# Moving three elementwise steps of the FFN (T1 differences, the q1 − q6 difference, activation low parts) from the Vector engine to GpSimd

A Trainium2 kernel in raw Bass, reviewed for correctness before it was run.

## The reference

~~~python
import math
import jax, jax.numpy as jnp
from jax import lax
import numpy as np
D_MODEL = 1024
BATCH = 1
SEQ = 512
DEPTH = 1
CHUNK = 64
Q_BLOCK = 128
D_MIX = D_MODEL
N_DIFF_HEADS = 4
DIFF_HEAD_DIM = 64
DIFF_V_DIM = 2 * DIFF_HEAD_DIM
D_ATTN = N_DIFF_HEADS * DIFF_V_DIM
D_RNN = D_MIX - D_ATTN
N_RNN_BLOCKS = 8
RNN_BLOCK = D_RNN // N_RNN_BLOCKS
CONV_WIDTH = 4
RG_C = 8.0
ROPE_THETA = 500000.0
ROPE_DIM = DIFF_HEAD_DIM // 4
D_FF = 2816
D_IN_PROJ = 3 * D_ATTN + 2 * D_RNN
EPS = 1e-6
NEG_INF = -1e30
kernel_name = "hybrid_diffattn_rglru_macaron"
def rms_norm(x, g):
    xf = x.astype(jnp.float32)
    y = xf * lax.rsqrt(jnp.mean(xf * xf, axis=-1, keepdims=True) + EPS)
    return (y * g.astype(jnp.float32)).astype(x.dtype)
def swiglu_ffn(h, w_in, w_out):
    gu = h @ w_in
    g, u = jnp.split(gu, 2, axis=-1)
    return (jax.nn.silu(g) * u) @ w_out
def rope_tables(positions):
    inv_freq = ROPE_THETA ** (-jnp.arange(0, ROPE_DIM, 2, dtype=jnp.float32) / ROPE_DIM)
    ang = positions.astype(jnp.float32)[..., None] * inv_freq
    return jnp.cos(ang)[:, :, None, None, :], jnp.sin(ang)[:, :, None, None, :]
def apply_partial_rope(x, cos, sin):
    xf = x.astype(jnp.float32)
    half = ROPE_DIM // 2
    x1, x2, rest = xf[..., :half], xf[..., half:ROPE_DIM], xf[..., ROPE_DIM:]
    out = jnp.concatenate([x1 * cos - x2 * sin, x2 * cos + x1 * sin, rest], axis=-1)
    return out.astype(x.dtype)
def diff_attention(q, k, v, cos, sin, q_norm, k_norm, lam, subln_norm, lambda_init):
    B, S, _ = q.shape
    q = q.reshape(B, S, N_DIFF_HEADS, 2, DIFF_HEAD_DIM)
    k = k.reshape(B, S, N_DIFF_HEADS, 2, DIFF_HEAD_DIM)
    v = v.reshape(B, S, N_DIFF_HEADS, DIFF_V_DIM)
    q = apply_partial_rope(rms_norm(q, q_norm), cos, sin)
    k = apply_partial_rope(rms_norm(k, k_norm), cos, sin)
    scale = DIFF_HEAD_DIM ** -0.5
    q = q.transpose(0, 2, 3, 1, 4) * scale
    k = k.transpose(0, 2, 3, 1, 4)
    v = v.transpose(0, 2, 1, 3)
    outs = []
    for blk in range(S // Q_BLOCK):
        q0 = blk * Q_BLOCK
        q1 = q0 + Q_BLOCK
        s = jnp.einsum('bhmqd,bhmkd->bhmqk', q[:, :, :, q0:q1], k[:, :, :, :q1]).astype(jnp.float32)
        q_chunk = (q0 + jnp.arange(Q_BLOCK)) // CHUNK
        k_chunk = jnp.arange(q1) // CHUNK
        mask = k_chunk[None, :] <= q_chunk[:, None]
        s = jnp.where(mask, s, NEG_INF)
        p = jax.nn.softmax(s, axis=-1)
        a = p[:, :, 0] - lam * p[:, :, 1]
        outs.append(jnp.einsum('bhqk,bhkd->bhqd', a.astype(v.dtype), v[:, :, :q1]))
    o = jnp.concatenate(outs, axis=2)
    o = rms_norm(o, subln_norm) * (1.0 - lambda_init)
    return o.transpose(0, 2, 1, 3).reshape(B, S, D_ATTN)
def _linear_combine(e1, e2):
    a1, b1 = e1
    a2, b2 = e2
    return a1 * a2, a2 * b1 + b2
def rg_lru_branch(xr, gate, conv_w, conv_b, w_a, b_a, w_x, b_x, a_param):
    B, S, _ = xr.shape
    xc = lax.conv_general_dilated(
        xr, conv_w[:, None, :], window_strides=(1,), padding=[(CONV_WIDTH - 1, 0)],
        dimension_numbers=('NWC', 'WIO', 'NWC'), feature_group_count=D_RNN) + conv_b
    xb = xc.reshape(B, S, N_RNN_BLOCKS, RNN_BLOCK)
    r = jax.nn.sigmoid((jnp.einsum('bsnc,ncd->bsnd', xb, w_a).reshape(B, S, D_RNN) + b_a).astype(jnp.float32))
    i = jax.nn.sigmoid((jnp.einsum('bsnc,ncd->bsnd', xb, w_x).reshape(B, S, D_RNN) + b_x).astype(jnp.float32))
    log_a = -RG_C * r * jax.nn.softplus(-a_param.astype(jnp.float32))
    a = jnp.exp(log_a)
    mult = jnp.sqrt(-jnp.expm1(2.0 * log_a))
    b = mult * i * xc.astype(jnp.float32)
    _, h = lax.associative_scan(_linear_combine, (a, b), axis=1)
    y = h * jax.nn.gelu(gate.astype(jnp.float32), approximate=True)
    return y.astype(xr.dtype)
def setup_inputs(seed: int = 0) -> dict:
    key = jax.random.key(seed)
    ks = jax.random.split(key, 26)
    f32 = jnp.float32
    def nrm(k, shape, scale):
        return jax.random.normal(k, shape, f32) * scale
    def gain(k, shape):
        return 1.0 + 0.05 * jax.random.normal(k, shape, f32)
    x = jax.random.normal(ks[0], (BATCH, SEQ, D_MODEL), f32)
    start = jax.random.randint(ks[1], (BATCH, 1), 0, 8 * SEQ, dtype=jnp.int32)
    positions = start + jnp.arange(SEQ, dtype=jnp.int32)[None, :]
    a_init = jax.random.uniform(ks[21], (DEPTH, D_RNN), f32, 0.9, 0.999)
    return {
        "x": x,
        "positions": positions,
        "ffn1_norm": gain(ks[2], (DEPTH, D_MODEL)),
        "ffn1_w_in": nrm(ks[3], (DEPTH, D_MODEL, 2 * D_FF), D_MODEL ** -0.5),
        "ffn1_w_out": nrm(ks[4], (DEPTH, D_FF, D_MODEL), D_FF ** -0.5),
        "mix_norm": gain(ks[5], (DEPTH, D_MODEL)),
        "w_in_proj": nrm(ks[6], (DEPTH, D_MODEL, D_IN_PROJ), D_MODEL ** -0.5),
        "q_norm": gain(ks[7], (DEPTH, DIFF_HEAD_DIM)),
        "k_norm": gain(ks[8], (DEPTH, DIFF_HEAD_DIM)),
        "lambda_q1": nrm(ks[9], (DEPTH, DIFF_HEAD_DIM), 0.1),
        "lambda_k1": nrm(ks[10], (DEPTH, DIFF_HEAD_DIM), 0.1),
        "lambda_q2": nrm(ks[11], (DEPTH, DIFF_HEAD_DIM), 0.1),
        "lambda_k2": nrm(ks[12], (DEPTH, DIFF_HEAD_DIM), 0.1),
        "subln_norm": gain(ks[13], (DEPTH, DIFF_V_DIM)),
        "conv_w": nrm(ks[14], (DEPTH, CONV_WIDTH, D_RNN), CONV_WIDTH ** -0.5),
        "conv_b": nrm(ks[15], (DEPTH, D_RNN), 0.01),
        "rg_w_a": nrm(ks[16], (DEPTH, N_RNN_BLOCKS, RNN_BLOCK, RNN_BLOCK), RNN_BLOCK ** -0.5),
        "rg_b_a": nrm(ks[17], (DEPTH, D_RNN), 0.01),
        "rg_w_x": nrm(ks[18], (DEPTH, N_RNN_BLOCKS, RNN_BLOCK, RNN_BLOCK), RNN_BLOCK ** -0.5),
        "rg_b_x": nrm(ks[19], (DEPTH, D_RNN), 0.01),
        "rg_a_param": jnp.log(a_init) - jnp.log1p(-a_init),
        "w_out_proj": nrm(ks[20], (DEPTH, D_MIX, D_MODEL), D_MIX ** -0.5),
        "ffn2_norm": gain(ks[22], (DEPTH, D_MODEL)),
        "ffn2_w_in": nrm(ks[23], (DEPTH, D_MODEL, 2 * D_FF), D_MODEL ** -0.5),
        "ffn2_w_out": nrm(ks[24], (DEPTH, D_FF, D_MODEL), D_FF ** -0.5),
    }
def reference(x, positions, ffn1_norm, ffn1_w_in, ffn1_w_out, mix_norm, w_in_proj,
              q_norm, k_norm, lambda_q1, lambda_k1, lambda_q2, lambda_k2, subln_norm,
              conv_w, conv_b, rg_w_a, rg_b_a, rg_w_x, rg_b_x, rg_a_param, w_out_proj,
              ffn2_norm, ffn2_w_in, ffn2_w_out):
    cos, sin = rope_tables(positions)
    for l in range(DEPTH):
        lambda_init = 0.8 - 0.6 * math.exp(-0.3 * l)
        x = x + 0.5 * swiglu_ffn(rms_norm(x, ffn1_norm[l]), ffn1_w_in[l], ffn1_w_out[l])
        h = rms_norm(x, mix_norm[l])
        proj = h @ w_in_proj[l]
        q, k, v, xr, gate = jnp.split(
            proj, [D_ATTN, 2 * D_ATTN, 3 * D_ATTN, 3 * D_ATTN + D_RNN], axis=-1)
        lam = (jnp.exp(jnp.sum(lambda_q1[l].astype(jnp.float32) * lambda_k1[l].astype(jnp.float32)))
               - jnp.exp(jnp.sum(lambda_q2[l].astype(jnp.float32) * lambda_k2[l].astype(jnp.float32)))
               + lambda_init)
        y_attn = diff_attention(q, k, v, cos, sin, q_norm[l], k_norm[l], lam,
                                subln_norm[l], lambda_init)
        y_rnn = rg_lru_branch(xr, gate, conv_w[l], conv_b[l], rg_w_a[l], rg_b_a[l],
                              rg_w_x[l], rg_b_x[l], rg_a_param[l])
        x = x + jnp.concatenate([y_attn, y_rnn], axis=-1) @ w_out_proj[l]
        x = x + 0.5 * swiglu_ffn(rms_norm(x, ffn2_norm[l]), ffn2_w_in[l], ffn2_w_out[l])
    return x
_drawn_inputs = setup_inputs
def setup_inputs(seed=0):
    import zlib
    import numpy as np
    out = dict(_drawn_inputs(seed))
    spreads = {}
    factors = {'lambda_q1': 23.188,
     'lambda_k1': 37.001,
     'conv_b': 6.527,
     'rg_b_a': 64.0,
     'rg_b_x': 47.367,
     'ffn2_norm': 3.29,
     'lambda_q2': 8.0,
     'lambda_k2': 8.0}
    for name, (base, spread) in spreads.items():
        noise = np.random.default_rng([zlib.crc32(name.encode()), seed]).standard_normal(out[name].shape)
        drawn = base * np.exp(spread * noise) if base else spread * noise
        out[name] = __import__('jax').numpy.asarray(drawn.astype(out[name].dtype))
    for name, factor in factors.items():
        out[name] = (out[name] * factor).astype(out[name].dtype)
    return out
~~~

## The kernel before

This version passed the check below.

Parts that the change does not touch are left out, as marked.

~~~python
import math
from contextlib import ExitStack
import numpy as np
import concourse.bass as bass
from concourse import mybir
F32 = mybir.dt.float32
F32R = mybir.dt.float32r
BF16 = mybir.dt.bfloat16
I32 = mybir.dt.int32
ALU = mybir.AluOpType
ACT = mybir.ActivationFunctionType
AX = mybir.AxisListType
P = 128
D_MODEL = 1024
SEQ = 512
D_FF = 2816
HEADS = 4
MAP_DIM = 64
V_DIM = 128
D_ATTN = HEADS * V_DIM
D_RNN = D_MODEL - D_ATTN
CONV = 4
ROPE_HALF = MAP_DIM // 8
MAPS = 2 * HEADS
EPS = 1e-6
RG_C = 8.0
LAMBDA_INIT = 0.8 - 0.6 * math.exp(-0.3 * 0)
ROPE_THETA = 500000.0
NEG_INF = -1e30
KT = D_MODEL // P
FT = D_FF // P
TT = SEQ // P
RT = D_RNN // P
GROUP = (10, 12)
FIRST_TILE = (0, GROUP[0])
PLAIN = (4, 4)
SLOT = KT * 2 * P
IN_COLS = KT * 2 * P
BLOCK = (KT // 2) * P
A_COLS = 3 * BLOCK
OUT_COLS = tuple(n * P for n in GROUP)
MIX_COLS = 4 * SEQ
HALF = SEQ // 2
FFN_CHUNKS = FT + 2 * KT
OUT_AT = (GROUP[0], FFN_CHUNKS - KT)
IN_AT = (0, GROUP[0] + KT)
C_IN1 = 0
C_RNN = C_IN1 + FFN_CHUNKS
C_QKV = C_RNN + RT
C_PROJ = C_QKV + 6
C_IN2 = C_PROJ + 4
C_END = C_IN2 + FFN_CHUNKS
C_FFN = (C_IN1, C_IN2)
W_BASE = (0, FT - PLAIN[0])
def kind(c):
    if C_RNN <= c < C_IN2 or c >= C_END:
        return "M" if c < C_END else None
# ... lines 58 to 61 left out
    return "P" if k < PLAIN[f] else "W"
def tile_of(k):
    return k if k < GROUP[0] else k - KT
def wino_of(c):
    f = int(c >= C_IN2)
    return W_BASE[f] + tile_of(c - C_FFN[f]) - PLAIN[f]
# ... lines 68 to 70 left out
COL_CONV = 3 * KT
COL_CB = COL_CONV + CONV * RT
COL_BA, COL_BX, COL_AP = COL_CB + RT, COL_CB + 2 * RT, COL_CB + 3 * RT
COL_SUB = COL_CB + 4 * RT
COLS = COL_SUB + 1
# ... lines 76 to 85 left out
def build(nc, xT, pos, cols_in, rows_in, bd_in, w_in1, w_out1a, w_out1b, w_rnn, w_qkv, w_proj, w_in2, w_out2a, w_out2b, out):
    stack = ExitStack()
    with stack:
        def sb(name, shape, dt=F32):
            return stack.enter_context(nc.sbuf_tensor(name, shape, dt))
        def sem(name):
            return stack.enter_context(nc.semaphore(name))
# ... lines 93 to 113 left out
        ACT_AT, T_LO_AT, T_HI_AT, X_AT, RAW_AT, T_SHIFT = 20, 50, 66, 82, 90, 64
        act_hi = region("act_hi", [P, GROUP[1] * SEQ], F32R, tile_at(ACT_AT))
        act_lo = [region(f"act_lo{g}", [P, GROUP[g] * SEQ], F32R, tile_at(ACT_AT + (14, 12)[g])) for g in range(2)]
        pairbuf = [region(f"pairbuf{b}", [P, 4 * SEQ], F32, tile_at(ACT_AT + (10, 6)[b])) for b in range(2)]
        sums = region("sums", [P, 4 * BLOCK], F32, tile_at(ACT_AT + 24))
        up_s = region("up_s", [P, 2 * SEQ], F32, tile_at(ACT_AT + 28))
        t_lo = region("t_lo", [P, 2 * KT * SEQ], F32R, tile_at(T_LO_AT) + T_SHIFT)
        t_hi = region("t_hi", [P, 2 * KT * SEQ], F32R, tile_at(T_HI_AT) + T_SHIFT)
# ... lines 122 to 127 left out
        XP = SEQ + CONV - 1
# ... lines 129 to 168 left out
        bank = [stack.enter_context(nc.psum_tensor(f"bank{i}", [P, SEQ], F32)) for i in range(8)]
        SUM_BANKS, COL_BANK = (6, 4, 6), 5
        OUT_BANK = 6
        GATE_BANKS = (4, 5)
        AT_BANK, O_BANK = 4, 5
        PROJECT_STEPS = (2, 4, 5, 6, 8, 9, 10, 12, 13, 14)
        x_landed = [sem(f"x_landed{i}") for i in range(KT)]
        params_landed = [sem("cols_landed"), sem("params_landed")]
        bd_landed = sem("bd_landed")
        quarter_landed = [sem(f"quarter_landed{q}") for q in range(3)]
        quarter_high, quarter_low = sem("quarter_high"), sem("quarter_low")
        raw_landed = [sem("raw_landed0"), sem("raw_landed1")]
        high_made = sem("high_made")
        low_made = sem("low_made")
        chunk_used = sem("chunk_used")
        consts_made = sem("consts_made")
        pool_step = sem("pool_step")
        g_done = sem("g_done")
        g_scaled = sem("g_scaled")
        silu_made = sem("silu_made")
        minus_made = sem("minus_made")
        low_landed = [sem("low_landed0"), sem("low_landed1")]
        s13_made, s2_made, s4_made = sem("s13_made"), sem("s2_made"), sem("s4_made")
        s_high, s_low = sem("s_high"), sem("s_low")
        op_done, copied, post, t_made = sem("op_done"), sem("copied"), sem("post"), sem("t_made")
        t_base, t_step, t_sums, t_high, t_low = (sem(n) for n in ("t_base", "t_step", "t_sums", "t_high", "t_low"))
        y_taken = sem("y_taken")
        prod_made = sem("prod_made")
        act_high, act_low = sem("act_high"), sem("act_low")
        x_updated = sem("x_updated")
        sq_made, sq_added = sem("sq_made"), sem("sq_added")
        h_high, h_low = sem("h_high"), sem("h_low")
        sum_done, root_made, rstd_made = sem("sum_done"), sem("root_made"), sem("rstd_made")
        dve_step = sem("dve_step")
        ang_made, sin_made = sem("ang_made"), sem("sin_made")
        lam_dots, lam_exps, sp_in, sp_exp = sem("lam_dots"), sem("lam_exps"), sem("sp_in"), sem("sp_exp")
        col_done, col_made = sem("col_done"), sem("col_made")
        xr_done, xr_taken, gate_taken, xc_made = sem("xr_done"), sem("xr_taken"), sem("gate_taken"), sem("xc_made")
        gates_done, sigm_made = sem("gates_done"), sem("sigm_made")
        decay_made, tanh_made = sem("decay_made"), sem("tanh_made")
        var_made, mult_made, gelu_made, yr_made = sem("var_made"), sem("mult_made"), sem("gelu_made"), sem("yr_made")
        yr_high, yr_low = sem("yr_high"), sem("yr_low")
        qk_done, qk_sq, qk_scaled = sem("qk_done"), sem("qk_sq"), sem("qk_scaled")
        qk_root, qk_made = sem("qk_root"), sem("qk_made")
        v_done, v_made = sem("v_done"), sem("v_made")
        turned, turned_out = sem("turned"), sem("turned_out")
        s_done, negmax_made, exp_made, a_made = sem("s_done"), sem("negmax_made"), sem("exp_made"), sem("a_made")
        aT_done, aT_made, av_done, o_made = sem("aT_done"), sem("aT_made"), sem("av_done"), sem("o_made")
        o_root, o_scaled, oT_done = sem("o_root"), sem("o_scaled"), sem("oT_done")
        ya_high, ya_low = sem("ya_high"), sem("ya_low")
        p_done, p_added = sem("p_done"), sem("p_added")
        stored = sem("stored")
        def tile(t, k, n=SEQ):
            return t[:, bass.ds(k * n, n)]
        def h_tile(t, k):
            return t[:, k // 2 * 4 * SEQ + k % 2 * SEQ:k // 2 * 4 * SEQ + k % 2 * SEQ + SEQ]
        B12, B11, B22, B21, T1, T2, T3, T4 = range(8)
        MOVING = (T2, B11, T1, T3, B21, B22, T4)
        def s_place(op, s):
            at = {1: s * SLOT, 4: s * SLOT + BLOCK, 6: s * SLOT + 2 * BLOCK, 0: A_COLS, 5: SLOT + A_COLS, 2: 0, 3: BLOCK}[op]
            return (ws_hi, ws_lo, at) if op in (2, 3) else (w_hi, w_lo, at)
        def s_parts(op):
            hi, lo, at = s_place(op, 0)
            return hi[:, at:at + BLOCK], lo[:, at:at + BLOCK]
        S_OPS = (0, 2, 3, 5)
        def s_sum(op):
            n = {2: 0, 0: 1, 3: 2, 5: 3}[op]
            return sums[:, n * BLOCK:(n + 1) * BLOCK]
        def raw_block(c, n):
            return raw[:, c % 2 * SLOT + n * BLOCK:c % 2 * SLOT + (n + 1) * BLOCK]
        q_parts = [[region(f"q_part{m}{n}", [P, HALF], F32, tile_at((T_HI_AT, T_LO_AT)[m]) + T_SHIFT + n * 4 * KB2) for n in range(4)] for m in range(2)]
        def q6_copy(c):
            return q_parts[0][c % 2][:, :]
        def q1_copy(c):
            return q_parts[0][2 + c % 2][:, :]
        def q16(c):
            return q_parts[1][c % 2][:, :]
        def q15(c):
            return q_parts[1][2 + c % 2][:, :]
        def t_block(p, n):
            return pairbuf[p % 2][:, n * HALF:(n + 1) * HALF]
        def gain(f, k):
            col = (COL_G1, COL_G2)[f] + k
            return cols[:, col:col + 1]
        def part_bank(c, n):
            return bank[3 * (c % 2) + n][:, 0:HALF]
        PLAIN_BANKS = ((0, 1), (3, 4), (2, 7), (5, 6))
        def plain_bank(f, c, g):
            return bank[PLAIN_BANKS[c - C_FFN[f]][g]][:, :]
        def half(t, c, n):
            return t[:, c % 2 * SEQ + n * HALF:c % 2 * SEQ + (n + 1) * HALF]
        def both(t, c):
            return t[:, c % 2 * SEQ:(c % 2 + 1) * SEQ]
        def USED(c):
# ... lines 263 to 268 left out
        EARLY_SQUARES = 3
        UNITS = [(h, qb) for h in range(HEADS) for qb in range(TT)]
        X_UPDATED = (KT, 2 * KT, 3 * KT, 4 * KT)
        block = stack.enter_context(nc.Block())
        @block.sync
        def _(sp):
            sp.dma_start(cols[:, :], cols_in).then_inc(params_landed[0], 16)
            def load_x(i):
                sp.dma_start(tile(x, i), xT[i]).then_inc(x_landed[i], 16)
            def consumed(c):
                if kind(c) == "W":
                    w = wino_of(c)
                    sp.wait_ge(high_made, 2 * c + 2)
                    sp.wait_ge(s13_made, 2 * w + 2)
# ... lines 283 to 291 left out
            def load_ffn(f, first):
                c = C_FFN[f]
                w_in, w_outs = ((w_in1, (w_out1a, w_out1b)), (w_in2, (w_out2a, w_out2b)))[f]
                for g in range(2):
                    for n in range(GROUP[g]):
                        if (g, n) >= (0, first):
                            load(w_in, FIRST_TILE[g] + n, c + IN_AT[g] + n, IN_COLS)
                    for d in range(KT):
                        if (f, g, d) == (0, 1, 2):
# ... lines 301 to 303 left out
            for q in range(4):
                load_x(2 * q)
                part = slice(q * IN_COLS // 4, (q + 1) * IN_COLS // 4)
                sp.dma_start(raw[:, part], w_in1[0:P, part]).then_inc(quarter_landed[q] if q < 3 else raw_landed[0], 16)
                load_x(2 * q + 1)
# ... lines 309 to 316 left out
            for k in range(KT):
                sp.wait_ge(x_updated, X_UPDATED[3] + k + 1)
                sp.dma_start(out[k], tile(x, k)).then_inc(stored, 16)
            sp.wait_ge(stored, 16 * KT)
        CONSTS_FIRST = 2 + ROPE_HALF + 2
        CONSTS_ALL = CONSTS_FIRST + 2 + 4
        @block.gpsimd
        def _(pool):
            pool.sem_inc(chunk_used, 2)
            pool.sem_inc(y_taken, 2)
            pool.memset(eps[:, :], EPS).then_inc(consts_made, 1)
            pool.memset(ones[:, :], 1.0).then_inc(consts_made, 1)
            freq = np.float32(ROPE_THETA) ** (-np.arange(0, 2 * ROPE_HALF, 2, dtype=np.float32) / np.float32(2 * ROPE_HALF))
            for j in range(ROPE_HALF):
                pool.memset(small[:, 8 + j:9 + j], float(freq[j])).then_inc(consts_made, 1)
            pool.memset(sq_sum[:, :], 0.0).then_inc(consts_made, 1)
            pool.memset(ident[:, :], 0.0).then_inc(pool_step, 1)
            pool.wait_ge(pool_step, 1)
            pool.affine_select(out=ident[:, :], in_=ident[:, :], compare_op=ALU.not_equal, fill=1.0, base=0,
                               pattern=[[-1, P]], channel_multiplier=1).then_inc(consts_made, 1)
            def a_lows(c):
                w = wino_of(c)
                pool.wait_ge(minus_made, w + 1)
                at = c % 2 * SLOT
                pool.dma_start(w_lo[:, at:at + A_COLS].bitcast(F32), raw[:, at:at + A_COLS],
                               accum_op=ALU.add).then_inc(low_landed[c % 2], 16)
            def ffn(f):
                for c in range(C_FFN[f], C_FFN[f] + FFN_CHUNKS):
                    if kind(c) == "W":
                        a_lows(c)
            ffn(0)
            pool.wait_ge(chunk_used, USED(C_RNN - 1))
            pool.wait_ge(x_updated, X_UPDATED[1])
            pool.dma_start(bd[:, :], bd_in).then_inc(bd_landed, 16)
            for t in range(2):
                pool.memset(xrp[:, t * XP:t * XP + CONV - 1], 0.0).then_inc(consts_made, 1)
            pool.memset(mask[:, :], 0.0).then_inc(pool_step, 1)
            pool.wait_ge(pool_step, 2)
            for r in (0, MAP_DIM):
                pool.memset(mask[r:r + 1, 0:64], 1.0).then_inc(consts_made, 1)
                pool.memset(mask[r:r + 1, P:P + 64], NEG_INF).then_inc(consts_made, 1)
            ffn(1)
        @block.scalar
        def _(act):
            tables = [0]
# ... lines 362 to 364 left out
            def highs(c, size):
# ... lines 366 to 368 left out
                for j in range(2):
                    part = slice(slot * SLOT + j * size // 2, slot * SLOT + (j + 1) * size // 2)
                    act.activation(w_hi[:, part], raw[:, part], ACT.Copy).then_inc(high_made, 1)
            def gained(dst, k, gain_col):
# ... lines 373 to 384 left out
            def a_highs(c):
                at = c % 2 * SLOT
                for j in range(2):
                    part = slice(at + j * A_COLS // 2, at + (j + 1) * A_COLS // 2)
                    act.activation(w_hi[:, part], raw[:, part], ACT.Copy).then_inc(high_made, 1)
            def s_highs(c, op, last_user=None):
                w = wino_of(c)
                act.wait_ge(*{2: (s13_made, 2 * w + 1), 0: (s2_made, w + 1), 3: (s13_made, 2 * w + 2), 5: (s4_made, w + 1)}[op])
                if last_user is not None:
# ... lines 394 to 398 left out
            def copies(c, n):
                w = wino_of(c)
                act.wait_ge(op_done, 6 * w + n + 1)
                act.activation((q6_copy, q1_copy)[n](c), part_bank(c, 1 - n), ACT.Copy).then_inc(copied, 1)
            def silu(f, c):
                t = FT * f + tile_of(c - C_FFN[f])
                act.wait_ge(g_scaled, t + 1)
                act.activation(both(gate_s, c), both(gate_s, c), ACT.Silu).then_inc(silu_made, 1)
            def act_highs(f, c):
                n = tile_of(c - C_FFN[f])
                act.wait_ge(prod_made, FT * f + n + 1)
                act.activation(tile(act_hi, n - FIRST_TILE[n >= GROUP[0]]), both(up_s, c), ACT.Copy).then_inc(act_high, 1)
            def t_bases(f, p):
                if p >= 2:
                    act.wait_ge(t_low, KT // 2 * f + p - 1)
                k = 2 * p + 1
                act.activation(t_block(p, B22), x[:, k * SEQ:k * SEQ + HALF], ACT.Copy, scale=gain(f, k)).then_inc(t_base, 1)
            def t_highs(f, p):
                act.wait_ge(t_sums, KT // 2 * f + p + 1)
                at = p * 4 * SEQ + T1 * HALF
                act.activation(t_hi[:, at:at + HALF], t_block(p, T1), ACT.Copy, scale=gain(f, 2 * p))
                act.activation(t_hi[:, at + HALF:at + 4 * HALF], pairbuf[p % 2][:, T2 * HALF:(T4 + 1) * HALF], ACT.Copy).then_inc(t_high, 1)
            def plain_step(f, c):
                k = c - C_FFN[f]
                first_wino = C_FFN[f] + PLAIN[f]
                if k == 0:
                    for p in (0, 1):
# ... lines 426 to 444 left out
                if k == 3:
                    silu(f, c)
                    s_highs(first_wino, 5, c)
            def wino_step(f, c):
                following = kind(c + 1)
                copies(c, 0)
                if following == "W":
                    minus_highs(c + 1)
                else:
                    highs(c + 1, OUT_COLS[c - C_FFN[f] >= IN_AT[1]])
                copies(c, 1)
                if kind(c - 1) != "O":
                    act_highs(f, c - 1)
                if following == "W":
# ... lines 459 to 463 left out
                if following == "O":
                    act_highs(f, c)
            def out_step(f, c):
                g = int(c - C_FFN[f] >= OUT_AT[1])
                d = c - C_FFN[f] - OUT_AT[g]
# ... lines 469 to 486 left out
                if (f, g) == (0, 1):
                    act.wait_ge(x_updated, X_UPDATED[0] + d + 1)
                    if d >= 2:
                        act.wait_ge(sq_added, KT + d - 1)
# ... lines 491 to 521 left out
            for k in range(KT):
                act.wait_ge(x_landed[k], 16)
                gained(h_tile(t_hi, k), k, COL_G1)
                if k % 2 == 0:
# ... lines 526 to 643 left out
            for k in range(KT):
                if k == 4:
                    highs(C_PROJ + 4, IN_COLS)
                act.wait_ge(x_updated, X_UPDATED[1] + k + 1)
                gained(h_tile(t_hi, k), k, COL_G2)
                if k >= 2:
# ... lines 650 to 653 left out
        def _(dve):
# ... lines 655 to 659 left out
            def lows(c, size):
                slot = c % 2
                for j in range(2):
                    part = slice(slot * SLOT + j * size // 2, slot * SLOT + (j + 1) * size // 2)
                    dve.wait_ge(high_made, c * 2 + (j + 1))
                    dve.tensor_tensor(w_lo[:, part], raw[:, part], w_hi[:, part].bitcast(F32), ALU.subtract).then_inc(low_made, 1)
            def add_square(n, s):
                dve.wait_ge(sq_made, n + 1)
                if not (isinstance(n, int) and n == 0):
                    dve.wait_ge(sq_added, n)
                dve.tensor_tensor(sq_sum[:, :], sq_sum[:, :], sq[:, s * SEQ:(s + 1) * SEQ], ALU.add).then_inc(sq_added, 1)
            def gained(lo, hi, k, n, gain_col):
                dve.wait_ge(h_high, n + 1)
                dve.scalar_tensor_tensor(lo, tile(x, k), cols[:, bass.ds(k + gain_col, 1)],
                                         hi.bitcast(F32), ALU.mult, ALU.subtract).then_inc(h_low, 1)
            def reciprocal_root(n):
                dve.wait_ge(root_made, n)
                dve.reciprocal(rstd[:, :], rstd[:, :]).then_inc(rstd_made, 1)
                dve.wait_ge(rstd_made, n)
            def clear_squares():
                link(dve.memset(sq_sum[:, :], 0.0))
            LATER, EARLIER = slice(HALF, SEQ), slice(0, HALF)
            def t_made_of(f, p):
                even, odd = tile(x, 2 * p), tile(x, 2 * p + 1)
                g_even, g_odd = gain(f, 2 * p), gain(f, 2 * p + 1)
                steps = 2 * (KT // 2 * f + p)
                if p >= 2:
                    dve.wait_ge(t_low, KT // 2 * f + p - 1)
                dve.tensor_tensor(t_block(p, T1), even[:, LATER], even[:, EARLIER], ALU.subtract).then_inc(t_step, 1)
                dve.wait_ge(t_base, KT // 2 * f + p + 1)
                dve.scalar_tensor_tensor(t_block(p, T3), even[:, EARLIER], g_even, t_block(p, B22), ALU.mult, ALU.subtract)
                dve.wait_ge(t_step, steps + 1)
                dve.scalar_tensor_tensor(t_block(p, T2), t_block(p, T1), g_even, t_block(p, B22), ALU.mult, ALU.add).then_inc(t_step, 1)
                dve.wait_ge(t_step, steps + 2)
                dve.scalar_tensor_tensor(t_block(p, T4), odd[:, LATER], g_odd, t_block(p, T2), ALU.mult, ALU.subtract).then_inc(t_sums, 1)
            def t_lows(f, p):
                at = p * 4 * SEQ + T1 * HALF
                dve.wait_ge(t_high, KT // 2 * f + p + 1)
                dve.scalar_tensor_tensor(t_lo[:, at:at + HALF], t_block(p, T1), gain(f, 2 * p), t_hi[:, at:at + HALF].bitcast(F32),
                                         ALU.mult, ALU.subtract)
                dve.tensor_tensor(t_lo[:, at + HALF:at + 4 * HALF], pairbuf[p % 2][:, T2 * HALF:(T4 + 1) * HALF],
                                  t_hi[:, at + HALF:at + 4 * HALF].bitcast(F32), ALU.subtract).then_inc(t_low, 1)
            def s123(c):
                w = wino_of(c)
                dve.wait_ge(raw_landed[c % 2], 16 * (c // 2 + 1))
                if w:
                    dve.wait_ge(s_low, 4 * w - 1)
                dve.tensor_tensor(s_sum(2), raw_block(c, 3), raw_block(c, 2), ALU.add).then_inc(s13_made, 1)
                dve.tensor_tensor(s_sum(3), raw_block(c, 0), raw_block(c, 3), ALU.add).then_inc(s13_made, 1)
                dve.wait_ge(s13_made, 2 * w + 1)
                if w:
                    dve.wait_ge(s4_made, w)
                    dve.wait_ge(s_low, 4 * w - 3)
                dve.tensor_tensor(s_sum(0), s_sum(2), raw_block(c, 0), ALU.add).then_inc(s2_made, 1)
            def s4(c):
                w = wino_of(c)
                dve.wait_ge(s2_made, w + 1)
                if w:
                    dve.wait_ge(s_low, 4 * w)
                dve.tensor_tensor(s_sum(5), s_sum(0), raw_block(c, 1), ALU.add).then_inc(s4_made, 1)
            def s_lows(c, op):
                dve.wait_ge(s_high, 4 * wino_of(c) + S_OPS.index(op) + 1)
                hi, lo = s_parts(op)
                dve.tensor_tensor(lo, s_sum(op), hi.bitcast(F32), ALU.subtract).then_inc(s_low, 1)
            def take_q6(c):
                w = wino_of(c)
                dve.wait_ge(copied, 2 * w + 2)
                if w >= 2:
                    dve.wait_ge(post, 5 * w - 6)
                dve.tensor_tensor(q16(c), q1_copy(c), q6_copy(c), ALU.subtract).then_inc(t_made, 1)
            def take_q5(c):
                w = wino_of(c)
                dve.wait_ge(op_done, 6 * w + 3)
                if w >= 2:
                    dve.wait_ge(post, 5 * w - 8)
                dve.tensor_tensor(q15(c), part_bank(c, 2), q1_copy(c), ALU.add).then_inc(post, 1)
            def count_of(c):
                f = int(c >= C_IN2)
                return FT * f + tile_of(c - C_FFN[f])
            def up_earlier(c):
                w = wino_of(c)
                dve.wait_ge(post, 5 * w + 1)
                dve.wait_ge(act_low, count_of(c) - 1)
                dve.wait_ge(op_done, 6 * w + 4)
                dve.tensor_tensor(half(up_s, c, 0), part_bank(c, 1), q15(c), ALU.subtract).then_inc(post, 1)
            def gate_later(c):
                w = wino_of(c)
                dve.wait_ge(op_done, 6 * w + 5)
                dve.wait_ge(prod_made, count_of(c) - 1)
                dve.tensor_tensor(half(gate_s, c, 1), part_bank(c, 0), rstd[:, LATER], ALU.mult).then_inc(post, 1)
            def gate_earlier(c):
                w = wino_of(c)
                dve.wait_ge(t_made, w + 1)
                dve.wait_ge(op_done, 6 * w + 6)
                dve.tensor_tensor(half(gate_s, c, 0), part_bank(c, 2), q16(c), ALU.add).then_inc(post, 1)
                dve.wait_ge(post, 5 * w + 4)
                dve.tensor_tensor(half(gate_s, c, 0), half(gate_s, c, 0), rstd[:, EARLIER], ALU.mult).then_inc(g_scaled, 1)
            def up_later(c):
                dve.wait_ge(chunk_used, USED(c))
                dve.tensor_tensor(half(up_s, c, 1), part_bank(c, 1), q1_copy(c), ALU.subtract).then_inc(post, 1)
            def product(f, c):
                dve.wait_ge(silu_made, FT * f + tile_of(c - C_FFN[f]) + 1)
                if kind(c) == "W":
                    dve.wait_ge(post, 5 * wino_of(c) + 5)
                    up = both(up_s, c)
                else:
                    dve.wait_ge(chunk_used, USED(c))
                    if c - C_FFN[f] >= 2:
                        dve.wait_ge(act_low, FT * f + c - C_FFN[f] - 1)
                    up = plain_bank(f, c, 1)
                dve.tensor_tensor(both(up_s, c), up, both(gate_s, c), ALU.mult).then_inc(prod_made, 1)
            def act_lows(f, c):
                n = tile_of(c - C_FFN[f])
                g = int(n >= GROUP[0])
                dve.wait_ge(act_high, FT * f + n + 1)
                dve.tensor_tensor(tile(act_lo[g], n - FIRST_TILE[g]), both(up_s, c), tile(act_hi, n - FIRST_TILE[g]).bitcast(F32),
                                  ALU.subtract).then_inc(act_low, 1)
            def gate(f, c):
                k = c - C_FFN[f]
                dve.wait_ge(g_done, (0, PLAIN[0])[f] + k + 1)
                if k >= 2:
                    dve.wait_ge(prod_made, FT * f + k - 1)
                dve.tensor_tensor(both(gate_s, c), plain_bank(f, c, 0), rstd[:, :], ALU.mult).then_inc(g_scaled, 1)
            def plain_step(f, c):
                k = c - C_FFN[f]
                first_wino = C_FFN[f] + PLAIN[f]
                if k == 0:
                    gate(f, c)
                    t_lows(f, 0)
                    product(f, c)
                    t_lows(f, 1)
                    act_lows(f, c)
                    lows(c + 3, IN_COLS)
                if k == 1:
                    gate(f, c)
                    t_made_of(f, 2)
                    product(f, c)
                    t_made_of(f, 3)
                    act_lows(f, c)
                    s123(first_wino)
                if k == 2:
                    gate(f, c)
                    t_lows(f, 2)
                    product(f, c)
                    t_lows(f, 3)
                    s4(first_wino)
                    s_lows(first_wino, 0)
                    act_lows(f, c)
                    s_lows(first_wino, 2)
                    s_lows(first_wino, 3)
                if k == 3:
                    gate(f, c)
                    product(f, c)
                    s_lows(first_wino, 5)
                    s123(first_wino + 1)
            def wino_step(f, c):
                following = kind(c + 1)
                if following == "W":
                    s4(c + 1)
                take_q6(c)
                take_q5(c)
                if kind(c - 1) != "O":
                    act_lows(f, c - 1)
                if following == "W":
                    s_lows(c + 1, 0)
                up_earlier(c)
                if following == "W":
                    s_lows(c + 1, 2)
                    s_lows(c + 1, 3)
                else:
                    lows(c + 1, OUT_COLS[c - C_FFN[f] >= IN_AT[1]])
                if kind(c + 2) == "W":
                    s123(c + 2)
                gate_later(c)
                gate_earlier(c)
                if following == "W":
                    s_lows(c + 1, 5)
                up_later(c)
                product(f, c)
                if following == "O":
                    act_lows(f, c)
            def out_step(f, c):
                g = int(c - C_FFN[f] >= OUT_AT[1])
                d = c - C_FFN[f] - OUT_AT[g]
                following = kind(c + 1)
                if following == "W":
                    s4(c + 1)
                    for op in S_OPS:
                        s_lows(c + 1, op)
                elif following:
                    lows(c + 1, OUT_COLS[g] if following == "O" else IN_COLS)
                if f == 0:
                    {(0, 1): angles, (1, 2): rotation_and_dots, (1, 4): lambda_factors, (1, 5): channel_decay}.get((g, d), int)()
                if (f, g, d) == (0, 0, 0):
                    clear_squares()
                o = 2 * KT * f + KT * g + d
                s = c % 2
                dve.wait_ge(chunk_used, USED(c))
                dve.scalar_tensor_tensor(both(up_s, c), bank[OUT_BANK + s][:, :], 0.5, rstd[:, :], ALU.mult, ALU.mult).then_inc(y_taken, 1)
                dve.wait_ge(y_taken, 2 + o + 1)
                dve.tensor_tensor(tile(x, d), tile(x, d), both(up_s, c), ALU.add).then_inc(x_updated, 1)
                if (f, g) == (0, 1):
                    dve.wait_ge(x_updated, X_UPDATED[0] + d + 1)
                    gained(tile(h_lo, d), tile(h_hi, d), d, d + KT, COL_GM)
                    add_square(d + KT, d % 2)
                if kind(c + 2) == "W":
                    s123(c + 2)
            def angles():
# ... lines 868 to 875 left out
                ROUND = 1.5 * 2.0 ** 23
# ... lines 877 to 879 left out
                link(dve.tensor_scalar(turns_hi, turns_hi, -ROUND * 2.0 ** 11, None, ALU.add))
                link(dve.tensor_tensor(turns, turns, turns_hi, ALU.subtract))
                for part in two_pi_parts():
                    for n in (turns_hi, turns):
# ... lines 884 to 900 left out
            def lambda_factors():
                dve.wait_ge(lam_exps, 1)
                link(dve.tensor_tensor(small[:, 0:1], small[:, 2:3], small[:, 3:4], ALU.subtract))
                neg_lam, inv_c = small[:, 1:2], map_gain[:, 0:1]
                link(dve.tensor_scalar(neg_lam, small[:, 0:1], LAMBDA_INIT, -1.0, ALU.add, ALU.mult))
# ... lines 906 to 911 left out
            def channel_decay():
# ... lines 913 to 918 left out
                TERMS = 8
# ... lines 920 to 927 left out
            def ffn(f):
# ... lines 929 to 944 left out
                for c in range(c0, c0 + FFN_CHUNKS):
                    {"P": plain_step, "W": wino_step, "O": out_step}[kind(c)](f, c)
            dve.wait_ge(params_landed[0], 16)
            dve.wait_ge(consts_made, CONSTS_FIRST)
            for k in range(KT):
                gained(h_tile(t_lo, k), h_tile(t_hi, k), k, k, COL_G1)
                if k % 2 == 0:
# ... lines 952 to 954 left out
                    dve.tensor_tensor(w_lo[:, part], raw[:, part], w_hi[:, part].bitcast(F32),
                                      ALU.subtract).then_inc((quarter_low, low_made)[q % 2], 1)
            ffn(0)
            lows(C_RNN + 1, IN_COLS)
# ... lines 959 to 998 left out
            def y_lows(t):
                dve.wait_ge(yr_high, t + 1)
                dve.tensor_tensor(tile(yr_lo, t), tile(ib, t), tile(yr_hi, t).bitcast(F32), ALU.subtract).then_inc(yr_low, 1)
            dve.wait_ge(consts_made, CONSTS_ALL)
            for t in range(RT):
# ... lines 1004 to 1029 left out
            def rotate(s, dst):
# ... lines 1031 to 1041 left out
                dve.wait_ge(dve_step, links[0])
                dve.tensor_tensor(x1, tmp[0], tmp[1], ALU.subtract).then_inc(dve_step, 1)
                links[0] += 1
                link(dve.tensor_tensor(x2, tmp[2], tmp[3], ALU.add))
# ... lines 1046 to 1104 left out
            N = len(UNITS)
# ... lines 1106 to 1131 left out
            for h in range(HEADS):
                dve.wait_ge(ya_high, h + 1)
                dve.scalar_tensor_tensor(tile(ya_lo, h), bank[h][:, :], sub_gain[:, :], tile(ya_hi, h).bitcast(F32),
                                         ALU.mult, ALU.subtract).then_inc(ya_low, 1)
            for j in range(heads_at, KT):
                projected(j)
            lows(C_PROJ + 3, MIX_COLS)
            for k in range(KT):
# ... lines 1140 to 1145 left out
                dve.wait_ge(p_added, k + 1)
                dve.tensor_tensor(tile(x, k), bank[k][:, :], tile(x, k), ALU.add).then_inc(x_updated, 1)
                gained(h_tile(t_lo, k), h_tile(t_hi, k), k, 2 * KT + k, COL_G2)
                add_square(2 * KT + k, k % 2)
            ffn(1)
        @block.tensor
        def _(pe):
# ... lines 1153 to 1198 left out
            def seven_products(f, c, i=None):
                s, w = c % 2, wino_of(c)
                k = c - C_FFN[f]
                for op in range(7):
                    if op in S_OPS:
                        pe.wait_ge(s_low, count(i, 8, 4 * w + S_OPS.index(op) + 1))
                    if op == 0:
                        if k < PLAIN[f] + 2:
                            pe.wait_ge(prod_made, FT * f + k - 3)
                        else:
                            pe.wait_ge(post, count(i, 10, 5 * w - 5))
                    if op == 2 and k < PLAIN[f] + 2:
                        pe.wait_ge(g_scaled, FT * f + k - 1)
                    if op == 1:
                        pe.wait_ge(high_made, count(i, 4, 2 * c + 2))
                        pe.wait_ge(low_landed[s], count(i, 16, 16 * (w // 2 + 1)))
                    if op in (3, 4):
                        pe.wait_ge(copied, count(i, 4, 2 * w + op - 2))
                    if op in (5, 6):
                        pe.wait_ge(post, count(i, 10, 5 * w + op - 4))
                    dst = part_bank(c, (1, 0, 2, 1, 0, 2, 1)[op])
                    w_h, w_l, at = s_place(op, s)
# ... lines 1221 to 1226 left out
            def out_group(f, g):
                c0 = C_FFN[f] + OUT_AT[g]
                with pe.Fori(0, KT // 2) as i:
                    for s in range(2):
                        pe.wait_ge(low_made, i * 4 + (lows_through(c0) + 2 * s))
                        pe.wait_ge(y_taken, i * 2 + (2 * KT * f + KT * g + s + 1))
                        for k in range(GROUP[g]):
                            if k in (0, GROUP[g] - 1):
                                pe.wait_ge(act_low, FT * f + FIRST_TILE[g] + GROUP[g] - (k == 0))
                            mm = product(bank[OUT_BANK + s][:, :], weights(s, k * P),
                                         parts(act_hi, act_lo[g], k * SEQ), k == 0, k == GROUP[g] - 1)
# ... lines 1238 to 1378 left out
            N = len(UNITS)
# ... lines 1380 to 1411 left out
_OUT = (KT, P, SEQ)
def kernel(**inputs):
# ... lines 1414 to 1459 left out
    args = [nc.dram_tensor(f"{k}_dram", v.shape, mybir.dt.from_np(v.dtype), kind="ExternalInput").ap() for k, v in arrays.items()]
    args.append(nc.dram_tensor("out_dram", _OUT, F32, kind="ExternalOutput").ap())
# ... lines 1462 to 1465 left out
~~~

## The change

The Vector engine carries most of the elementwise work in the Winograd-style FFN, while GpSimd only issues the accumulating DMAs. The change gives GpSimd three SBUF-only subtractions: the T1 block of each pair (`t_ones`), `take_q6`, and `act_lows`. A new semaphore `t_one` hands T1 back to the Vector engine, and `t_made` and `act_low` keep their counts with GpSimd as the producer. GpSimd's program is split into the same plain, wino and out steps as the other engines.

~~~diff
--- before.py
+++ after.py
@@ -190,8 +190,9 @@
         low_landed = [sem("low_landed0"), sem("low_landed1")]
         s13_made, s2_made, s4_made = sem("s13_made"), sem("s2_made"), sem("s4_made")
         s_high, s_low = sem("s_high"), sem("s_low")
         op_done, copied, post, t_made = sem("op_done"), sem("copied"), sem("post"), sem("t_made")
+        t_one = sem("t_one")
         t_base, t_step, t_sums, t_high, t_low = (sem(n) for n in ("t_base", "t_step", "t_sums", "t_high", "t_low"))
         y_taken = sem("y_taken")
         prod_made = sem("prod_made")
         act_high, act_low = sem("act_high"), sem("act_low")
@@ -223,8 +224,9 @@
         def h_tile(t, k):
             return t[:, k // 2 * 4 * SEQ + k % 2 * SEQ:k // 2 * 4 * SEQ + k % 2 * SEQ + SEQ]
         B12, B11, B22, B21, T1, T2, T3, T4 = range(8)
         MOVING = (T2, B11, T1, T3, B21, B22, T4)
+        LATER, EARLIER = slice(HALF, SEQ), slice(0, HALF)
         def s_place(op, s):
             at = {1: s * SLOT, 4: s * SLOT + BLOCK, 6: s * SLOT + 2 * BLOCK, 0: A_COLS, 5: SLOT + A_COLS, 2: 0, 3: BLOCK}[op]
             return (ws_hi, ws_lo, at) if op in (2, 3) else (w_hi, w_lo, at)
         def s_parts(op):
@@ -339,12 +341,54 @@
                 pool.wait_ge(minus_made, w + 1)
                 at = c % 2 * SLOT
                 pool.dma_start(w_lo[:, at:at + A_COLS].bitcast(F32), raw[:, at:at + A_COLS],
                                accum_op=ALU.add).then_inc(low_landed[c % 2], 16)
+            def t_ones(f, p):
+                if f == 0:
+                    pool.wait_ge(x_landed[2 * p], 16)
+                else:
+                    pool.wait_ge(x_updated, X_UPDATED[1] + 2 * p + 1)
+                if p >= 2:
+                    pool.wait_ge(t_low, KT // 2 * f + p - 1)
+                even = tile(x, 2 * p)
+                pool.tensor_tensor(t_block(p, T1), even[:, LATER], even[:, EARLIER], ALU.subtract).then_inc(t_one, 1)
+            def take_q6(c):
+                w = wino_of(c)
+                pool.wait_ge(copied, 2 * w + 2)
+                if w >= 2:
+                    pool.wait_ge(post, 5 * w - 6)
+                pool.tensor_tensor(q16(c), q1_copy(c), q6_copy(c), ALU.subtract).then_inc(t_made, 1)
+            def act_lows(f, c):
+                n = tile_of(c - C_FFN[f])
+                g = int(n >= GROUP[0])
+                pool.wait_ge(act_high, FT * f + n + 1)
+                pool.tensor_tensor(tile(act_lo[g], n - FIRST_TILE[g]), both(up_s, c), tile(act_hi, n - FIRST_TILE[g]).bitcast(F32),
+                                   ALU.subtract).then_inc(act_low, 1)
+            def plain_step(f, c):
+                k = c - C_FFN[f]
+                if k == 0:
+                    for p in range(2):
+                        t_ones(f, p)
+                if k in (0, 1):
+                    t_ones(f, 2 + k)
+                    act_lows(f, c)
+                if k == 2:
+                    a_lows(C_FFN[f] + PLAIN[f])
+                    act_lows(f, c)
+            def wino_step(f, c):
+                if kind(c + 1) == "W":
+                    a_lows(c + 1)
+                take_q6(c)
+                if kind(c - 1) != "O":
+                    act_lows(f, c - 1)
+                if kind(c + 1) == "O":
+                    act_lows(f, c)
+            def out_step(f, c):
+                if kind(c + 1) == "W":
+                    a_lows(c + 1)
             def ffn(f):
                 for c in range(C_FFN[f], C_FFN[f] + FFN_CHUNKS):
-                    if kind(c) == "W":
-                        a_lows(c)
+                    {"P": plain_step, "W": wino_step, "O": out_step}[kind(c)](f, c)
             ffn(0)
             pool.wait_ge(chunk_used, USED(C_RNN - 1))
             pool.wait_ge(x_updated, X_UPDATED[1])
             pool.dma_start(bd[:, :], bd_in).then_inc(bd_landed, 16)
@@ -677,21 +721,18 @@
                 dve.reciprocal(rstd[:, :], rstd[:, :]).then_inc(rstd_made, 1)
                 dve.wait_ge(rstd_made, n)
             def clear_squares():
                 link(dve.memset(sq_sum[:, :], 0.0))
-            LATER, EARLIER = slice(HALF, SEQ), slice(0, HALF)
             def t_made_of(f, p):
                 even, odd = tile(x, 2 * p), tile(x, 2 * p + 1)
                 g_even, g_odd = gain(f, 2 * p), gain(f, 2 * p + 1)
-                steps = 2 * (KT // 2 * f + p)
                 if p >= 2:
                     dve.wait_ge(t_low, KT // 2 * f + p - 1)
-                dve.tensor_tensor(t_block(p, T1), even[:, LATER], even[:, EARLIER], ALU.subtract).then_inc(t_step, 1)
                 dve.wait_ge(t_base, KT // 2 * f + p + 1)
                 dve.scalar_tensor_tensor(t_block(p, T3), even[:, EARLIER], g_even, t_block(p, B22), ALU.mult, ALU.subtract)
-                dve.wait_ge(t_step, steps + 1)
+                dve.wait_ge(t_one, KT // 2 * f + p + 1)
                 dve.scalar_tensor_tensor(t_block(p, T2), t_block(p, T1), g_even, t_block(p, B22), ALU.mult, ALU.add).then_inc(t_step, 1)
-                dve.wait_ge(t_step, steps + 2)
+                dve.wait_ge(t_step, KT // 2 * f + p + 1)
                 dve.scalar_tensor_tensor(t_block(p, T4), odd[:, LATER], g_odd, t_block(p, T2), ALU.mult, ALU.subtract).then_inc(t_sums, 1)
             def t_lows(f, p):
                 at = p * 4 * SEQ + T1 * HALF
                 dve.wait_ge(t_high, KT // 2 * f + p + 1)
@@ -720,14 +761,8 @@
             def s_lows(c, op):
                 dve.wait_ge(s_high, 4 * wino_of(c) + S_OPS.index(op) + 1)
                 hi, lo = s_parts(op)
                 dve.tensor_tensor(lo, s_sum(op), hi.bitcast(F32), ALU.subtract).then_inc(s_low, 1)
-            def take_q6(c):
-                w = wino_of(c)
-                dve.wait_ge(copied, 2 * w + 2)
-                if w >= 2:
-                    dve.wait_ge(post, 5 * w - 6)
-                dve.tensor_tensor(q16(c), q1_copy(c), q6_copy(c), ALU.subtract).then_inc(t_made, 1)
             def take_q5(c):
                 w = wino_of(c)
                 dve.wait_ge(op_done, 6 * w + 3)
                 if w >= 2:
@@ -767,14 +802,8 @@
                     if c - C_FFN[f] >= 2:
                         dve.wait_ge(act_low, FT * f + c - C_FFN[f] - 1)
                     up = plain_bank(f, c, 1)
                 dve.tensor_tensor(both(up_s, c), up, both(gate_s, c), ALU.mult).then_inc(prod_made, 1)
-            def act_lows(f, c):
-                n = tile_of(c - C_FFN[f])
-                g = int(n >= GROUP[0])
-                dve.wait_ge(act_high, FT * f + n + 1)
-                dve.tensor_tensor(tile(act_lo[g], n - FIRST_TILE[g]), both(up_s, c), tile(act_hi, n - FIRST_TILE[g]).bitcast(F32),
-                                  ALU.subtract).then_inc(act_low, 1)
             def gate(f, c):
                 k = c - C_FFN[f]
                 dve.wait_ge(g_done, (0, PLAIN[0])[f] + k + 1)
                 if k >= 2:
@@ -787,25 +816,22 @@
                     gate(f, c)
                     t_lows(f, 0)
                     product(f, c)
                     t_lows(f, 1)
-                    act_lows(f, c)
                     lows(c + 3, IN_COLS)
                 if k == 1:
                     gate(f, c)
                     t_made_of(f, 2)
                     product(f, c)
                     t_made_of(f, 3)
-                    act_lows(f, c)
                     s123(first_wino)
                 if k == 2:
                     gate(f, c)
                     t_lows(f, 2)
                     product(f, c)
                     t_lows(f, 3)
                     s4(first_wino)
                     s_lows(first_wino, 0)
-                    act_lows(f, c)
                     s_lows(first_wino, 2)
                     s_lows(first_wino, 3)
                 if k == 3:
                     gate(f, c)
@@ -815,12 +841,9 @@
             def wino_step(f, c):
                 following = kind(c + 1)
                 if following == "W":
                     s4(c + 1)
-                take_q6(c)
                 take_q5(c)
-                if kind(c - 1) != "O":
-                    act_lows(f, c - 1)
                 if following == "W":
                     s_lows(c + 1, 0)
                 up_earlier(c)
                 if following == "W":
@@ -835,10 +858,8 @@
                 if following == "W":
                     s_lows(c + 1, 5)
                 up_later(c)
                 product(f, c)
-                if following == "O":
-                    act_lows(f, c)
             def out_step(f, c):
                 g = int(c - C_FFN[f] >= OUT_AT[1])
                 d = c - C_FFN[f] - OUT_AT[g]
                 following = kind(c + 1)
~~~

## The check

The check is the build for the chip, then a run in the instruction-level simulator with its race detector on. The run must end, and the outputs must be finite and agree with the reference within bounds. The ways it can end:

A. it passes
B. a data race: two accesses to the same memory (SBUF, PSUM or DRAM) that nothing orders, a PSUM bank conflict among them
C. a semaphore race: a wait that different increments can meet, or an increment or clear that is not ordered with a wait and can change what the wait sees
D. deadlock or hang: instructions wait on each other for ever, whether the build finds the cycle, the simulator stops, or the run times out
E. NaN or inf turns up in an output or on the way
F. wrong values: finite, but they differ from the reference by more than the check allows
G. a read of memory that was never written or still holds another tile's data, or an access out of bounds
H. the build refuses the kernel: no space, an operand or instruction that the hardware rules do not allow, or a check of the builder such as low-precision accumulation
I. the chip stops the program with an error

## The review, before the run

**Least trusted place: `take_q5`, now that `take_q6` no longer runs ahead of it on the Vector engine.**

`take_q5` computes `part_bank(c, 2)` + `q1_copy(c)`. ScalarE writes `q1_copy(c)` in `copies(c, 1)`, the increment that brings `copied` to 2w+2. `take_q5` waits only for `dve.wait_ge(op_done, 6 * w + 3)` and, from w = 2, an older `post`.

In the old order, `take_q6(c)` stood just before it on the same queue with `dve.wait_ge(copied, 2 * w + 2)`. That wait covered `take_q5` too. The change moves it to GpSimd and puts nothing in its place.

Other paths that might supply the order:
- `op_done` 6w+3 is PE's op 2. PE waits for `copied` only `if op in (3, 4)`, that is 2w+1 at op 3 and 2w+2 at op 4, both after op 2. Op 2 itself waits for `s_low` and, early on, `g_scaled`.
- Before `take_q5`, the Vector engine runs only `s4(c + 1)`, which waits for its own `s2_made` and `s_low`.
- `t_made` would carry the order, but it is awaited later, in `gate_earlier`.

At w = 0 (c = 4), `take_q5` needs `op_done` ≥ 3 while the copy signals `copied` = 2, and no edge joins them. The window is real: between its two copies ScalarE runs `minus_highs(c + 1)`, so `copies(c, 1)` can trail op 2. The read could return old `t_hi` B12 data or the copy from w−2. This is an unordered SBUF write and read in every wino chunk.

**Second doubt: `t_ones` with f = 1.** It writes T1 into `pairbuf` at `x_updated` ≥ 17 and 19, while PE may still be projecting later tiles. `pairbuf` spans region tiles 26–34. Whether `ya_hi` or `ya_lo` lies there is in lines not shown, so this stays open.

**Checked and safe**
- `q16` reuse: `post` ≥ 5w−6 is `gate_earlier` of w−2. The parities of w and c agree, since `C_IN2` = 52.
- `q6_copy`/`q1_copy` overwrite after GpSimd's read: PE op 0 waits for `post` ≥ 5w−5. That includes `gate_earlier(w−2)`, which waited for `t_made`. The first two chunks of f = 1 are ordered through all of f = 0.
- `up_later` also reads `q1_copy`, but it waits for `chunk_used`, and PE passed op 4's `copied` wait first.
- `up_s`: `up_earlier` waits for `act_low` ≥ t−1, so tile t−2 is finished. Out steps wait for `chunk_used`, and PE's last k waited for all `act_low`.
- `act_hi`/`act_lo` between groups: tile 10 needs `prod_made`, which follows all out steps of group 0.
- T1 reuse: `t_low` ≥ 4f+p−1 follows the Vector and ScalarE reads of pair p−2. `t_step` now counts one per pair, and its wait is 4f+p+1, which matches.
- x reads: `x_landed[2p]`, or the projection's `x_updated`. `t_one` precedes any later x write.
- Deadlock: `a_lows(c+1)` needs `minus_made` after `copies(c, 0)`. PE's chunk c−1 needs `act_lows(c−3)` and `take_q6(c−2)`, both earlier in GpSimd's program. In plain step 2, `product` at k = 3 needs only `act_low` ≥ 2.
- Semaphores: `act_low`, `t_made` and `t_one` each have a single incrementing engine.
- GpSimd touches only SBUF here, which the Trainium skill's PSUM page requires. Shapes and dtypes are those the Vector engine used, and the float32r output on GpSimd is a small build risk.
- Names: `LATER` and `EARLIER` moved to the enclosing scope, and both engines see them.

Chances: A 5%, B 87%, C 1%, D 2%, E 1%, F 2%, G 1%, H 1%, I 0%.

Forecast: B

## The result

The version failed with a data race.

~~~text
RaceCondition: Single-core race (core 0)
READ(q_part02_94) without proper synchronization with prior op WRITE(q_part02_94) which is Activation instruction #57, but this READ is only synchronized with Activation instructions through #54.
Prior Instruction I-850 : ACT Activation wait:S[op_done]>=2 out=[dt.float32@q_part02_94_set:[[256, 128], [1, 256]]] in=[dt.float32@bank0_set:[[512, 128], [1, 256]], 0, 1, 0] func=ActivationFunctionType.Copy  update:S[copied]++1
Current Instruction I-2449 : DVE TensorTensor wait:S[op_done]>=3 out=[dt.float32@q_part12_98_set:[[256, 128], [1, 256]]] in=[dt.float32@bank2_set:[[512, 128], [1, 256]], dt.float32@q_part02_94_set:[[256, 128], [1, 256]]] op=AluOpType.add  update:S[post]++1
~~~

## The repair

A later version passed the same check. Against the failing version:

~~~diff
--- before.py
+++ after.py
@@ -758,18 +758,19 @@
                 if w:
                     dve.wait_ge(s_low, 4 * w)
                 dve.tensor_tensor(s_sum(5), s_sum(0), raw_block(c, 1), ALU.add).then_inc(s4_made, 1)
             def s_lows(c, op):
                 dve.wait_ge(s_high, 4 * wino_of(c) + S_OPS.index(op) + 1)
                 hi, lo = s_parts(op)
                 dve.tensor_tensor(lo, s_sum(op), hi.bitcast(F32), ALU.subtract).then_inc(s_low, 1)
             def take_q5(c):
                 w = wino_of(c)
+                dve.wait_ge(copied, 2 * w + 2)
                 dve.wait_ge(op_done, 6 * w + 3)
                 if w >= 2:
                     dve.wait_ge(post, 5 * w - 8)
                 dve.tensor_tensor(q15(c), part_bank(c, 2), q1_copy(c), ALU.add).then_inc(post, 1)
             def count_of(c):
                 f = int(c >= C_IN2)
                 return FT * f + tile_of(c - C_FFN[f])
             def up_earlier(c):
                 w = wino_of(c)
~~~

## Why

**The fault.** The change moved `take_q6` from the Vector engine to GpSimd. Its wait `wait_ge(copied, 2 * w + 2)` went with it. That wait had also protected the next call on the Vector engine, `take_q5(c)`, because the old `wino_step` ran `take_q6(c)` and then `take_q5(c)` on one queue.

`take_q5` reads `q1_copy(c)`, which ScalarE writes in `copies(c, 1)`. After the change its own waits are `dve.wait_ge(op_done, 6 * w + 3)` and, for w ≥ 2, `dve.wait_ge(post, 5 * w - 8)`. Neither involves the copy.

**The message, counted out.** The first wino chunk is c = 4 with w = 0.
- `copies(4, 1)` waits for `op_done` ≥ 6·0 + 1 + 1 = 2 and reads `part_bank(4, 0)`, which is `bank[0]`. It writes `q_parts[0][2 + 4 % 2]`, named `q_part02`. This matches the printed Activation with `wait:S[op_done]>=2`.
- `take_q5(4)` waits for `op_done` ≥ 3 and reads `bank[2]` and `q_part02`. It writes `q_parts[1][2]`, named `q_part12`. This matches the printed TensorTensor.

The two waits are 2 and 3 on the same PE counter. The Vector engine's wait shows that PE finished its op 2. It does not show that ScalarE has acted on the earlier count of 2.

PE could have carried the order, but it waits for `copied` only `if op in (3, 4)`, after op 2. ScalarE also runs `copies(c, 0)` and then, when the next chunk is a wino chunk, `minus_highs(c + 1)` before `copies(c, 1)`. The tool accordingly finds the Vector engine synchronised only through Activation #54 while the copy is #57.

`gate_earlier` does wait for `t_made`, which now implies `copied`, but it comes after `take_q5`.

**The repair.** One line is added to `take_q5`: `dve.wait_ge(copied, 2 * w + 2)`. ScalarE increments `copied` twice per wino chunk, and `copies(c, 1)` makes the increment that reaches 2w+2. The wait therefore orders the exact write before the exact read, in every chunk. It cures the fault and does not merely silence the check.

It adds no new cycle. The wait inside `copies(c, 1)` is `op_done` 6w+2, which is below the 6w+3 already awaited. The ScalarE steps queued ahead of it have waits of their own, partly in lines left out, but the Vector engine made the same `copied` wait at this place before the change, and the repaired version ran to its end. The line is the only difference shown.

The rest of the move was unchanged when the repaired version passed: `t_ones`, `act_lows` on GpSimd, `t_one` and the new `t_step` counts. None of it therefore fails this check.

**Not settled.** The report shows only the w = 0 pair. That the same gap exists in later chunks follows from the code and was not run separately. The contents of `minus_highs` are among lines left out, so Activation #54 is not tied to a particular call here. Whether the values would really have come out wrong was not shown.

## On a chip

It can do harm on a chip: `take_q5` could read `q1_copy` before ScalarE has written it, and stale data would then pass through `q15` into `up_earlier`, with nothing in the kernel to signal it. This rests on the code and on the Trainium skill's "Trainium Architecture — The Big Picture", which says that engines run in parallel, meet only through semaphores, and that unsynchronised access to the same memory is a real hazard. How often the timing would lose the race is not shown.

## The review in hindsight

The review was right, and it named both the pair of instructions and the missing wait. The deciding step was to ask what the moved call had given its old neighbour: "That wait covered `take_q5` too." It then went through the other possible edges (PE's ops 3 and 4, `s4(c + 1)`, `t_made`) and found each one too late or unrelated. Its w = 0 arithmetic, `op_done` 3 against `copied` 2, agrees with the report.

Two statements went a little past the evidence. "old `t_hi` B12 data" depends on `KB2`, whose value is not printed. "in every wino chunk" is sound from the code, but the tool showed only the first.

The second doubt, `t_ones` with f = 1 writing into `pairbuf`, was fairly left open because the layout lines are left out. The repaired version passed with `t_ones` unchanged, so the check found nothing there.

## What to carry to other kernels

When an instruction moves to another engine, list every semaphore wait that leaves with it, and check each later instruction on the old engine that relied on that wait through queue order. For each operand of those instructions, name the producer and the wait that covers it. A wait on a semaphore that the producer also waits on, like `op_done` ≥ 6w+3 here, does not by itself show that the producer has finished; check whether the increment that meets the wait was itself ordered after the producer.
